# A change to a kernel

A Trainium2 kernel in raw Bass for eight cores. Each change is traced through the code before it is run; then its result is given, and at the end why.

## The inputs

From the reference program:

~~~python
D_MODEL = 2048
BATCH = 32
SEQ = 256
DEPTH = 2
DEC_BATCH = 4
DEC_SEQ = 1024
PAST_LEN = 256
GRID_W = 64
N_BRANCH = 4
BRANCH_W = D_MODEL // 2
QK_NOPE = 128
QK_ROPE = 64
V_HEAD = 128
N_HEADS = BRANCH_W // V_HEAD
Q_LORA = 512
KV_LORA = 256
ROPE_BASE = 10000.0
Q_BLOCK = 128
SHORT_K = 3
POOL_WINDOWS = (2, 4, 8, 16)
POOL_GROUPS = 4
POOL_GW = BRANCH_W // POOL_GROUPS
CONF_K = 31
EPS = 1e-6
SEG_SIZES = (Q_LORA, KV_LORA + QK_ROPE, BRANCH_W,
             BRANCH_W, BRANCH_W, BRANCH_W, BRANCH_W,
             BRANCH_W, BRANCH_W,
             2 * BRANCH_W, BRANCH_W,
             N_BRANCH * D_MODEL)
IN_COLS = Q_LORA + KV_LORA + QK_ROPE + 10 * BRANCH_W + N_BRANCH * D_MODEL
kernel_name = "hybrid_mla_conv_pool_conformer_diffusion_step"
def setup_inputs(seed: int = 0) -> dict:
    key = jax.random.key(seed)
    ks = jax.random.split(key, 26)
    f32 = jnp.float32
    nrm = lambda k, shape, s: jax.random.normal(k, shape, f32) * s
    D, W = D_MODEL, BRANCH_W
    return {
        'x_prompt': nrm(ks[0], (BATCH, SEQ, D), 1.0),
        'x_sample': nrm(ks[1], (DEC_BATCH, DEC_SEQ, D), 1.0),
        'cache_kv': nrm(ks[2], (DEC_BATCH, DEPTH, PAST_LEN, KV_LORA + QK_ROPE), 1.0),
        'c': nrm(ks[3], (DEC_BATCH, D), 1.0),
        'c_ctx': nrm(ks[4], (D,), 1.0),
        'w_ada': nrm(ks[5], (DEPTH, D, 3 * D), 0.5 * D ** -0.5),
        'b_ada': nrm(ks[6], (DEPTH, 3 * D), 0.02),
        'norm_w': 1.0 + nrm(ks[7], (DEPTH, D), 0.05),
        'w_in': nrm(ks[8], (DEPTH, D, IN_COLS), D ** -0.5),
        'q_norm_w': 1.0 + nrm(ks[9], (DEPTH, Q_LORA), 0.05),
        'w_qb': nrm(ks[10], (DEPTH, Q_LORA, N_HEADS * (QK_NOPE + QK_ROPE)), Q_LORA ** -0.5),
        'kv_norm_w': 1.0 + nrm(ks[11], (DEPTH, KV_LORA), 0.05),
        'w_kvb': nrm(ks[12], (DEPTH, KV_LORA, N_HEADS * (QK_NOPE + V_HEAD)), KV_LORA ** -0.5),
        'conv3_w': nrm(ks[13], (DEPTH, SHORT_K, W), SHORT_K ** -0.5),
        'conv3_b': nrm(ks[14], (DEPTH, W), 0.02),
        'pool_w': nrm(ks[15], (DEPTH, POOL_GROUPS, POOL_GW, POOL_GW), POOL_GW ** -0.5),
        'pool_scale': 1.0 + nrm(ks[16], (DEPTH, W), 0.05),
        'dw_w': nrm(ks[17], (DEPTH, CONF_K, W), CONF_K ** -0.5),
        'dw_b': nrm(ks[18], (DEPTH, W), 0.02),
        'cln_w': 1.0 + nrm(ks[19], (DEPTH, W), 0.05),
        'cln_b': nrm(ks[20], (DEPTH, W), 0.02),
        'w_bproj': nrm(ks[21], (DEPTH, N_BRANCH, W, D), W ** -0.5),
        'w_out': nrm(ks[22], (DEPTH, D, D), D ** -0.5),
        'final_norm_w': 1.0 + nrm(ks[23], (D,), 0.05),
    }
~~~

## The kernel

This version passes the check below. Parts that the changes do not touch are left out, as marked.

~~~python
import contextlib
import numpy as np
import concourse.bass as bass
import concourse.mybir as mybir
from concourse.bass_utils import run_bass_kernel_spmd
F32, BF16 = mybir.dt.float32, mybir.dt.bfloat16
AF = mybir.ActivationFunctionType
ALU = mybir.AluOpType
AX = mybir.AxisListType
D = 2048
W = 1024
EPS = 1e-6
# ... lines 13 to 29 left out
TG = (1024, 512)
ORDER = ((0, 0), (0, 1), (1, 0), (1, 1))
SC = 192.0 ** -0.5
KB = 1024
# ... lines 34 to 38 left out
        self.at = {}
        self.plan = plan.get(name, {}) if plan else None
    def up(self, key, by=1):
        assert key not in self.at, (self.name, key)
        self.n += by
        self.at[key] = self.n
        return self.sem, by
# ... lines 46 to 53 left out
    def wait_ge(self, sig, key):
        v = sig.value(key)
        if self.had.get(sig.name, 0) < v:
            self.h.wait_ge(sig.sem, v)
            self.had[sig.name] = v
# ... lines 59 to 62 left out
def build_program(plan=None):
    nc = bass.Bass("TRN2", target_bir_lowering=False)
    di = lambda n, s, dt=F32: nc.dram_tensor(n, s, dt, kind="ExternalInput").ap()
    do = lambda n, s: nc.dram_tensor(n, s, F32, kind="ExternalOutput").ap()
    xin = [di("x0", [D, TG[0]]), di("x1", [D, TG[1]])]
# ... lines 68 to 90 left out
    scr = [[nc.dram_tensor(f"scr{l}_{g}", [D, TG[g]], F32, kind="Internal").ap() for g in range(2)] for l in range(2)]
    wcopy = [nc.dram_tensor(f"wcopy{l}", [NCOPY, 128, 2048], BF16, kind="Internal").ap() for l in range(2)]
    with contextlib.ExitStack() as es:
# ... lines 94 to 113 left out
        S = lambda n: Signal(nc, es, n, plan)
        pe_tile, act_tile, dve_tile = S("pe_tile"), S("act_tile"), S("dve_tile")
        NW = 11
        w_in_slot = [S(f"w_slot{i}") for i in range(NW)]
# ... lines 118 to 130 stand in the diff
        pe, act, dve, pool, sp = (Engine(h) for h in (nc.tensor, nc.scalar, nc.vector, nc.gpsimd, nc.sync))
        HT, YA, YB, YC, YD, WR, SCR = (k * KB for k in (0, 32, 48, 64, 80, 96, 140))
        YS = (YA, YB, YC, YD)
        def vw(off, dt, n, p0=0, parts=128):
            if dt == BF16:
                return arena[p0:p0 + parts, off // 4:(off + 2 * n) // 4].bitcast(BF16)
            return arena[p0:p0 + parts, off // 4:off // 4 + n]
        def ch(off, dt, n, c, t0=0, t1=None, p0=0, parts=128):
            t1 = n if t1 is None else t1
            sz = 2 if dt == BF16 else 4
            return vw(off + (c * n + t0) * sz, dt, t1 - t0, p0, parts)
# ... lines 142 to 159 left out
        GS = [G(0), G(1)]
# ... lines 161 to 164 left out
        rv_v = lambda th: vw(SCR + 36 * KB + th * 2 * KB, F32, 512)
        krv_v = lambda th: vw(SCR + 8 * KB + th * 2 * KB, F32, 512)
        rope_v = lambda i: vw(YD + i * 4 * KB, F32, 1024)
        wsw_v = lambda: vw(SCR + 12 * KB, BF16, 4096)
# ... lines 169 to 175 stand in the diff
        ksw_v = lambda: vw(SCR + 52 * KB, BF16, 2048)
# ... lines 177 to 192 stand in the diff
        upb_o = lambda i: YB + 9216 + i * 2304
        dg_v = lambda i, k: vw(YC + i * 6 * KB + k * 256, BF16, 128)
        sgb_v = lambda i, t0, t1: vw(SCR + 32 * KB + (i % 2) * 4 * KB + t0 * 4, F32, t1 - t0)
        lsum_v = lambda k, th: vw(SCR + 40 * KB + (k * 2 + th) * 2 * KB, F32, 512)
# ... lines 197 to 202 left out
        gbs_v = lambda c, t0, t1: vw(SCR + 40 * KB + (c % 2) * 4 * KB + t0 * 4, F32, t1 - t0)
# ... lines 204 to 209 left out
        etmp_v = lambda ns, e: vw(SCR + 23040 + e * 128, F32, ns * 8).rearrange("p (s e) -> p s e", e=8)
        pooled_v = lambda g, gi, cc, *t: ch(SCR + 24 * KB + (gi % 2) * 4 * KB, BF16, TG[g], cc, *t)
        gcs_v = lambda g, cc, *t: ch(SCR + 32 * KB, F32, TG[g], cc, *t)
# ... lines 213 to 233 stand in the diff
            return amod[l][:, g * 16 + k:g * 16 + k + 1]
        def gate_c(l, g, k):
            return modT[l][:, (32 + k) * 2 + g:(32 + k) * 2 + g + 1]
        def padv(off, gs, d, th=None):
# ... lines 238 to 271 left out
        ADA_STEPS = [(0, nb) for nb in range(8, 12)] + [(1, nb) for nb in range(12)]
        def ada_tick(l, g, n):
            return ADA_STEPS[n] if (l, g) == (0, 0) else None
# ... lines 275 to 283 stand in the diff
            steps = 8 * gs.NH
            return f1 + (fn - f1) * m // steps, f1 + (fn - f1) * (m + 1) // steps
        def ga_parts(gs):
            return (4, 8, 16) if gs.GEN else (2, 5, 8)
        NEXT = {(0, 0): (0, 1), (0, 1): (1, 0), (1, 0): (1, 1), (1, 1): None}
        def pe_program():
# ... lines 290 to 308 left out
            def wt(wkey):
# ... lines 310 to 313 left out
                pe.wait_ge(w_in_slot[n % NW], wkey)
# ... lines 315 to 347 left out
            def square_sum(src, made, key, freed):
                pe.wait_ge(*made)
                b = claim(key, act_tile, freed)
                group(bk(b), [(ones, src)], key)
# ... lines 352 to 444 left out
            def attention(l, g):
                gs = GS[g]
                it, nkt, Lk = gs.items, gs.nkt, gs.Lk
# ... lines 448 to 474 left out
                def values(i):
# ... lines 476 to 484 left out
                    buf = (i // gs.QB) % 2
# ... lines 486 to 496 left out
            def branch_d(l, g):
# ... lines 498 to 517 left out
                stage1(0)
                for c in range(8):
# ... lines 520 to 526 stand in the diff
                    b = claim(key, act_tile, (l, g, "mean", th))
                    group(bk(b), [(ones, lsum_v(0, th))], key)
# ... lines 529 to 531 left out
            def b_units(l, g, c, names):
                for name in names:
                    for th in range(GS[g].NH):
                        proj(l, g, name, c, th, "dve" if name == "xc" else "act")
            def branch_b(l, g):
                for c in range(8):
# ... lines 538 to 544 stand in the diff
                gs = GS[g]
                def stage1(name, c):
# ... lines 547 to 568 left out
            def merge(l, g):
                gs = GS[g]
                for j in range(16):
# ... lines 572 to 575 left out
                    for th in range(gs.NH):
                        sl = (th * 512, th * 512 + 512)
                        for i in (0, 1, 3, 2):
                            ng, nb = wl[i // 2][i % 2], wl[i // 2][2]
# ... lines 580 to 586 left out
                            pe.wait_ge(dve_tile, (l, g, "ydone") if i == 2 else (l, g, "yb", 7))
# ... lines 588 to 590 left out
            def output(l, g):
                gs = GS[g]
                nxt = NEXT[(l, g)]
                pe.wait_ge(dve_tile, (l, g, "mg", 15, gs.NH - 1))
                for j in range(16):
                    w = wt(("wout", l, g, j))
                    wv = wslot(w).rearrange("p (k m) -> p k m", k=16)
                    for th in range(gs.NH):
                        n = j * gs.NH + th
# ... lines 600 to 618 stand in the diff
                pe.wait_ge(dve_tile, (l, g, "hT"))
                low_rank(l, g)
# ... lines 621 to 627 left out
        def pool_program():
            place, came = {}, {}
            def copy_out(n):
# ... lines 631 to 634 left out
                size = weight_source(wkey)[1]
                place[(l, what)] = sum(1 for q in place if q[0] == l)
# ... lines 637 to 642 stand in the diff
                    old = worder[n - NW]
                    pool.wait_ge(pe_tile, w_last[n - NW])
                    if old[0] != "ada" and old[2] == 0:
                        pool.wait_ge(w_copied[n % NW], old)
                if wkey[0] != "ada" and wkey[2] == 1:
                    what = (wkey[1], (wkey[0],) + wkey[3:])
                    pool.wait_ge(w_copied[came[what] % NW], worder[came[what]])
                    src = wcopy[wkey[1]][place[what]][:, 0:size]
                pool.h.dma_start(out=wslot(n)[:, 0:size], in_=src).then_inc(*w_in_slot[n % NW].up(wkey, 16))
                if n >= 5:
                    copy_out(n - 5)
        def act_program():
            a = act.h
            def own():
                act.wait_all(act_tile)
            def evict(out, key, func=AF.Copy, scale=1.0, parts=128, n=512, done=None):
                act.wait_ge(pe_tile, key)
                a.activation(out=out, in_=bk(bank_of[key], 0, n, parts), func=func, scale=scale).then_inc(*act_tile.up(done or key))
            def norm_apply(l, g, m):
                k, th = m % 16, m // 16
                act.wait_ge(dve_tile, (l, g, "nx", m))
                a.activation(out=hT_v(g, k, th * 512, th * 512 + 512), in_=nx_v(l, g, m), func=AF.Identity,
                             bias=shift_c(l, g, k), scale=scale_c(l, g, k)).then_inc(*act_tile.up((l, g, "na", m)))
# ... lines 666 to 671 left out
            def low_rank(l, g):
                gs = GS[g]
                f0, f1, fn = ga_parts(gs)
                prev = ORDER[ORDER.index((l, g)) - 1] if (l, g) != ORDER[0] else None
# ... lines 676 to 679 left out
                act.wait_ge(dve_tile, (l, g, "hT"))
                if prev:
                    act.wait_ge(pe_tile, prev + ("o", 16 * GS[prev[1]].NH - 1))
# ... lines 683 to 738 left out
                if gs.GEN:
                    for c in range(3):
                        act.wait_ge(d_cache[c], (l, g))
# ... lines 742 to 745 left out
                for h in range(8):
                    for k0 in range(0, gs.LK, 512):
                        m = min(512, gs.LK - k0)
                        if h == 0 and k0 == 0:
                            act.wait_ge(d_kvo[2], (l, g))
# ... lines 751 to 759 left out
            def attention(l, g):
                gs = GS[g]
                it, nkt, Lk = gs.items, gs.nkt, gs.Lk
                n_it = len(it)
                own()
                for c in range(2):
                    act.wait_ge(d_kvo[c], (l, g))
# ... lines 767 to 774 stand in the diff
                    j = i - 3
# ... lines 776 to 782 stand in the diff
                        n8 = min(8, nkt)
                        qi = it[j][4]
                        a.activation(out=PT_v(g, buf, 0, n8, qi * 128, qi * 128 + 128), in_=bkb(bank_of[key], n8 * 128).rearrange("p (k q) -> p k q", k=n8),
                                     func=AF.Copy).then_inc(*act_tile.up((l, g, "pc", j, 0)))
            def branch_d(l, g):
# ... lines 788 to 802 left out
                def stage2(c):
                    for th in range(gs.NH):
# ... lines 805 to 811 left out
                        a.activation(out=lsq_v(n), in_=bk(bank_of[key]), func=AF.Square, bias=pcol(l, "dwb", c)).then_inc(*act_tile.up((l, g, "lsq", c, th)))
                act.wait_ge(dve_tile, (l, g, "attend"))
                act.wait_ge(pe_tile, (l, g, "po", len(gs.items) - 1))
                own()
                stage1(0)
                for c in range(8):
                    if c + 1 < 8:
                        stage1(c + 1)
# ... lines 820 to 825 stand in the diff
                    act.wait_ge(dve_tile, (l, g, "var", th))
                    a.activation(out=rstd_v(th), in_=rstd_v(th), func=AF.Sqrt, bias=epsT[:], scale=1.0).then_inc(*act_tile.up((l, g, "sd", th)))
            def b_gate(l, g, c):
                if c >= 2:
                    act.wait_ge(dve_tile, (l, g, "yb", c - 2))
                for th in range(GS[g].NH):
                    evict(bgs_v(c, th * 512, th * 512 + 512), (l, g, "bg", c, th))
            def ln_apply(l, g, c):
                gs = GS[g]
                for th in range(gs.NH):
                    n = c * gs.NH + th
                    act.wait_ge(dve_tile, (l, g, "lx", c, th))
                    a.activation(out=lt_v(n), in_=lt_v(n), func=AF.Silu, bias=pcol(l, "clnb", c), scale=pcol(l, "clnw", c)).then_inc(
                        *act_tile.up((l, g, "ls", c, th)))
            def branch_b(l, g):
                gs = GS[g]
                act.wait_ge(pe_tile, (l, g, "l2", gs.NH - 1))
# ... lines 843 to 849 stand in the diff
                    if c >= 1:
# ... lines 851 to 856 stand in the diff
                own()
# ... lines 858 to 870 left out
                def evict(out, key, func=AF.Copy, sp_in=False):
                    act.wait_ge(pe_tile, key)
                    src = bk(bank_of[key])
                    a.activation(out=out, in_=hv(src) if sp_in else src, func=func).then_inc(*act_tile.up(key))
# ... lines 875 to 881 left out
            def merge(l, g):
                gs = GS[g]
                n = 0
                for j in range(16):
                    for th in range(gs.NH):
                        for i in (0, 1, 3, 2):
                            if n >= 8:
# ... lines 889 to 894 stand in the diff
                act.wait_ge(pe_tile, (l, g, "mbp", 15, gs.NH - 1, 2))
                own()
                for n in range(16 * gs.NH):
                    act.wait_ge(dve_tile, (l, g, "o", n))
# ... lines 899 to 914 stand in the diff
            act.wait_ge(dve_tile, "eps")
            for m in range(32):
                k, th = m % 16, m // 16
                act.wait_ge(d_x[k], (0, 0, k))
# ... lines 919 to 922 left out
                a.activation(out=xsq_v(m) if k > 0 else xs2_v(th), in_=nx_v(0, 0, m), func=AF.Square).then_inc(*act_tile.up((0, 0, "xsq", m)))
# ... lines 924 to 930 left out
            act_tile.at[(0, 0, "hT")] = act_tile.n
# ... lines 932 to 940 left out
        def dve_program():
            d = dve.h
            def own():
                dve.wait_all(dve_tile)
            def tt_(out, x, y, op, key):
                d.tensor_tensor(out=out, in0=x, in1=y, op=op).then_inc(*dve_tile.up(key))
            def evict(out, key, scale=None, parts=128, n=512):
                dve.wait_ge(pe_tile, key)
                src = bk(bank_of[key], 0, n, parts)
                if scale is None:
                    d.tensor_copy(out=out, in_=src).then_inc(*dve_tile.up(key))
                else:
                    d.tensor_scalar(out=out, in0=src, scalar1=scale, scalar2=None, op0=ALU.mult).then_inc(*dve_tile.up(key))
            def ada_row(la, nb, i):
                key = ("ada", la, nb)
                dve.wait_ge(pe_tile, key + (3,))
                if 2 <= i < 8:
                    dve.wait_ge(pe_tile, ("adat", 0, ADA_FIRST[i - 2]))
                d.tensor_copy(out=brow_v(i), in_=bk(bank_of[key], parts=2)).then_inc(*dve_tile.up(key))
            def ada_col(la, nb):
                key = ("adat", la, nb)
                dve.wait_ge(pe_tile, key)
                tt_(modT[la][:, nb * 8:nb * 8 + 8], bk(bank_of[key], 0, 8), baT[la][:, nb * 8:nb * 8 + 8], ALU.add, key)
                if 4 <= nb < 8:
                    own()
                    q = nb - 4
                    mv = modT[la][:].rearrange("p (c j) -> p j c", j=2)
                    for cnd in range(2):
                        d.scalar_tensor_tensor(out=amod[la][:, cnd * 16 + 4 * q:cnd * 16 + 4 * q + 4], in0=mv[:, cnd, 16 + 4 * q:20 + 4 * q], scalar=1.0,
                                               in1=pvs[la][:, PV["normw"] + 4 * q:PV["normw"] + 4 * q + 4], op0=ALU.add, op1=ALU.mult).then_inc(
                            *dve_tile.up(("am", la, cnd, q)))
                    dve_tile.at[("mod", la, q)] = dve_tile.n
            def norm_scale(l, g, m):
                th = m // 16
                dve.wait_ge(d_x[m % 16], (l, g, m if l + g else m % 16))
                xv = nx_v(l, g, m)
                tt_(xv, xv, rs_v(th * 512, th * 512 + 512), ALU.mult, (l, g, "nx", m))
            def invert(v, made, key):
                dve.wait_ge(act_tile, made)
                d.reciprocal(out=v, in_=v).then_inc(*dve_tile.up(key))
# ... lines 981 to 992 left out
            def low_rank(l, g):
                gs = GS[g]
                n = 0
# ... lines 996 to 1002 stand in the diff
                if gs.GEN:
                    wk = worder.index(("kpe", l, g))
                    dve.wait_ge(w_in_slot[wk % NW], ("kpe", l, g))
# ... lines 1006 to 1113 left out
            def attention(l, g):
                gs = GS[g]
                it, nkt, Lk = gs.items, gs.nkt, gs.Lk
# ... lines 1117 to 1120 left out
                for i in range(n_it + 5):
                    if i < n_it:
                        dve.wait_ge(pe_tile, (l, g, "S", i))
# ... lines 1124 to 1145 left out
                    if 0 <= j < n_it and nkt > 8:
                        key = (l, g, "pt", j, 8)
                        qi = it[j][4]
                        prev = (j // gs.QB) * gs.QB - 1 - gs.QB
                        if prev >= 0:
                            dve.wait_ge(pe_tile, (l, g, "po", prev))
# ... lines 1152 to 1162 left out
                dve.wait_ge(pe_tile, (l, g, "po", len(gs.items) - 1))
# ... lines 1164 to 1244 left out
            def branch_b(l, g):
# ... lines 1246 to 1249 left out
                for c in range(8):
                    ad = ada_tick(l, g, 8 + c)
# ... lines 1252 to 1257 stand in the diff
                        dve.wait_ge(pe_tile, key)
                        dve.wait_ge(act_tile, (l, g, "cg", c, th))
                        tt_(padv(cxp_o, gs, 0, th), hv(bk(bank_of[key])), hv(cgs_v(th * 512, th * 512 + 512)), ALU.mult, key)
# ... lines 1261 to 1266 left out
                    d.tensor_scalar(out=av, in0=padv(cxp_o, gs, -1), scalar1=pcol(l, "c3w", c * 3), scalar2=pcol(l, "c3b", c), op0=ALU.mult, op1=ALU.add).then_inc(
                        *dve_tile.up((l, g, "c30", c)))
                    own()
                    d.scalar_tensor_tensor(out=av, in0=padv(cxp_o, gs, 0), scalar=pcol(l, "c3w", c * 3 + 1), in1=av, op0=ALU.mult, op1=ALU.add).then_inc(
                        *dve_tile.up((l, g, "c31", c)))
                    own()
                    d.scalar_tensor_tensor(out=av, in0=padv(cxp_o, gs, 1), scalar=pcol(l, "c3w", c * 3 + 2), in1=av, op0=ALU.mult, op1=ALU.add).then_inc(
# ... lines 1274 to 1277 left out
                    dve.wait_ge(act_tile, (l, g, "gb", c, gs.NH - 1))
                    tt_(acc, acc, bgs_v(c, 0, gs.T), ALU.mult, (l, g, "yb0", c))
                    own()
                    tt_(y_v(g, 1, c), acc, gbs_v(c, 0, gs.T), ALU.mult, (l, g, "yb", c))
            def branch_c(l, g):
# ... lines 1283 to 1288 stand in the diff
                for i in range(3):
                    d.memset(vw(bufA_o(i), F32, gs.NWP), 0.0).then_inc(*dve_tile.up((l, g, "az", i)))
                d.memset(vw(bufB_o, F32, 2 * gs.NWP if gs.GEN else gs.NWP), 0.0).then_inc(*dve_tile.up((l, g, "bz")))
                if not gs.GEN:
                    d.memset(vw(bufC_o, F32, gs.NWP), 0.0).then_inc(*dve_tile.up((l, g, "bz2")))
                dve_tile.at[(l, g, "cinit")] = dve_tile.n
                N = gs.NWP
                def stage2(c):
# ... lines 1297 to 1314 left out
                    dve.wait_ge(d_invc, (l, g))
# ... lines 1316 to 1336 left out
                dve_tile.at[(l, g, "ydone")] = dve_tile.n
            def merge(l, g):
                gs = GS[g]
                n = 0
                for j in range(16):
                    for th in range(gs.NH):
# ... lines 1343 to 1348 left out
                        tt_(sg_v(n), sg_v(n), sg_v(n + 1), ALU.add, (l, g, "ma", j, th))
                        tt_(sg_v(n + 2), sg_v(n + 2), sg_v(n + 3), ALU.add, (l, g, "mb", j, th))
                        own()
                        tt_(mg_v(g, j, th * 512, th * 512 + 512), sg_v(n), sg_v(n + 2), ALU.add, (l, g, "mg", j, th))
# ... lines 1353 to 1358 stand in the diff
                N = 16 * gs.NH
                own()
                def add_square(n):
                    th = n % gs.NH
                    dve.wait_ge(act_tile, (l, g, "osq", n))
                    if n >= gs.NH:
                        own()
                        tt_(os2_v(th), os2_v(th), osq_v(n), ALU.add, (l, g, "oadd", n))
                for n in range(N):
# ... lines 1368 to 1387 stand in the diff
                        norm_scale(*nxt, m)
                add_square(N - 1)
# ... lines 1390 to 1396 stand in the diff
                dve.wait_ge(d_fx[m % 8], m)
                xv = fx_v(m)
                d.scalar_tensor_tensor(out=xv, in0=xv, scalar=fnwT[:, k:k + 1], in1=rs_v(th * 512, th * 512 + 512), op0=ALU.mult, op1=ALU.mult).then_inc(
                    *dve_tile.up(("fy", m)))
            d.memset(epsT[:], EPS).then_inc(*dve_tile.up("eps"))
            for k in range(10):
                dve.wait_ge(d_const[k], "c")
            def first_adds(m0, m1):
                for m in range(m0, m1):
                    k, th = m % 16, m // 16
                    if k == 0:
                        continue
                    dve.wait_ge(act_tile, (0, 0, "xsq", m))
                    own()
                    tt_(xs2_v(th), xs2_v(th), xsq_v(m), ALU.add, (0, 0, "xadd", m))
                    if k == 15:
                        dve_tile.at[(0, 0, "xs2", th)] = dve_tile.n
# ... lines 1414 to 1439 stand in the diff
                attention(l, g)
                branch_d(l, g)
# ... lines 1442 to 1447 left out
            for n in range(16):
                yv = yo_v(1, 1, n)
                d.scalar_tensor_tensor(out=yv, in0=yv, scalar=fnwT[:, n:n + 1], in1=rs_v(0, 512), op0=ALU.mult, op1=ALU.mult).then_inc(*dve_tile.up(("fz", n)))
        def sp_program():
            s = sp.h
            def part(dram, k, th):
                return dram[k * 128:(k + 1) * 128, th * 512:(th + 1) * 512]
            def norm_load(l, g, m):
                k, th = m % 16, m // 16
                if l == 0:
                    src = part(xin[g], k, th)
# ... lines 1459 to 1467 stand in the diff
                if gs.GEN:
                    sp.wait_ge(act_tile, (l, g, "hT"))
                    sp.wait_ge(dve_tile, (l, g, "hT"))
                    for i in range(2):
                        s.dma_start(out=rope_v(i), in_=rope[i]).then_inc(*d_rope[i].up((l, g), 16))
                    sp.wait_ge(dve_tile, (l, g, "qz"))
                    s.dma_start(out=qTp_v(g, 0, 0, 8 * 1024, 64, 4), in_=qsel).then_inc(*d_mask[0].up((l, g), 16))
                    sp.wait_ge(dve_tile, (l, g, "kz"))
                    s.dma_start(out=kpT_v(0, 1280, 64, 4), in_=kmask).then_inc(*d_mask[1].up((l, g), 16))
                for th in range(gs.NH):
                    sp.wait_ge(act_tile, (l, g, "kpf", th))
                s.dma_start(out=kv_os[g][l, 256:320, :], in_=kpf_v(0, gs.T)).then_inc(*d_kvo[2].up((l, g), 16))
                if gs.GEN:
                    for th in range(gs.NH):
                        sp.wait_ge(pe_tile, (l, g, "qsum", th))
                    sp.wait_ge(dve_tile, (l, g, "kadd", 1))
                    for c in range(3):
                        out = cv_v(c) if c < 2 else cv_v(2, 64)
                        s.dma_start(out=out, in_=cache[l, c * 128:min(320, c * 128 + 128), :]).then_inc(*d_cache[c].up((l, g), 16))
                for c in range(2):
                    for th in range(gs.NH):
                        sp.wait_ge(dve_tile, (l, g, "kn", c, th))
                    s.dma_start(out=kv_os[g][l, c * 128:(c + 1) * 128, :], in_=ckv_v(g, c)).then_inc(*d_kvo[c].up((l, g), 16))
            def invc_load(l, g):
                n = 64 * GS[g].nseq
                if (l, g) != ORDER[0]:
                    sp.wait_ge(dve_tile, ORDER[ORDER.index((l, g)) - 1] + ("ydone",))
                s.dma_start(out=icT[:, 0:n], in_=bass.AP(invcs[g].tensor, 0, [[0, 128], [1, n]])).then_inc(*d_invc.up((l, g), 16))
            def final_load(m):
# ... lines 1497 to 1503 stand in the diff
                s.dma_start(out=part(youts[0], m // 2, m % 2), in_=fx_v(m)).then_inc(*d_fy[m % 8].up(m, 16))
            def output(l, g):
                gs = GS[g]
                nxt = NEXT[(l, g)]
                N = 16 * gs.NH
                xs = xin[g] if l == 0 else scr[0][g]
# ... lines 1510 to 1547 stand in the diff
                s.dma_start(out=out, in_=src).then_inc(*d_const[k].up("c", 16))
            for k in range(16):
                s.dma_start(out=ch(YA, F32, 1024, k), in_=xin[0][k * 128:(k + 1) * 128, :]).then_inc(*d_x[k].up((0, 0, k), 16))
            for l, g in ORDER:
                low_rank(l, g)
                invc_load(l, g)
                if (l, g) == (1, 1):
                    for th in range(2):
                        sp.wait_ge(dve_tile, (1, 0, "rsr", th))
                    for m in range(8):
                        final_load(m)
                    for m in range(32):
# ... lines 1560 to 1565 stand in the diff
                s.dma_start(out=part(youts[1], n, 0), in_=yo_v(1, 1, n)).then_inc(*d_last.up(n, 16))
            sp.wait_ge(d_last, 15)
            for m in range(24, 32):
                sp.wait_ge(d_fy[m % 8], m)
            for l, g in ORDER:
                for c in range(3):
                    sp.wait_ge(d_kvo[c], (l, g))
        pe_program()
        pool_program()
# ... lines 1575 to 1581 stand in the diff
    build_program()
    return build_program(build_program.plan)
# ... lines 1584 to 1707 left out
~~~

## The check

Each version is built for the chip and then run in the instruction-level simulator with its race detector on. The run must end, and the outputs must be finite and agree with the reference within bounds. A version can fail by a data race, a semaphore race, a deadlock, NaN or inf, wrong values, a read of memory that it has not written, or a refusal by the build. The simulator fills memory that was never written with NaN and refuses most reads of bytes that still belong to an earlier tile. The race detector takes semaphore waits and drains, with what follows from them, as order. Queue order serves between TensorE's matmuls and transposes, except in the row-tile case below; on another engine it does not order a compute instruction's write after an earlier compute instruction's read, whatever the distance. It also counts as data races, when nothing orders them, two engines on one PSUM bank and 32-partition quadrant, reads included; two matmuls from different row tiles of one tiling mode into one bank and quadrant; and two Pool instructions in which different Q7 cores both read or both write the same 16 partitions, the cores being counted from each operand's start partition. A wait on an engine's compute instruction covers its earlier compute instructions. Most reads of SBUF or PSUM bytes last written under another tensor's name are refused, padding included.

## Change 1, to the kernel above

~~~diff
--- before.py
+++ after.py
@@ -118,13 +118,14 @@
         w_copied = [S(f"w_copied{i}") for i in range(NW)]
         d_const = [S(f"d_const{i}") for i in range(10)]
         d_x = [S(f"d_x{i}") for i in range(16)]
+        d_xs = [S(f"d_xs{i}") for i in range(4)]
         d_rope = [S(f"d_rope{i}") for i in range(2)]
         d_mask = [S(f"d_mask{i}") for i in range(2)]
         d_cache = [S(f"d_cache{i}") for i in range(3)]
         d_kvo = [S(f"d_kvo{i}") for i in range(3)]
         d_invc = S("d_invc")
-        d_res = [S(f"d_res{i}") for i in range(16)]
-        d_yo = [S(f"d_yo{i}") for i in range(6)]
+        d_res = [S(f"d_res{i}") for i in range(12)]
+        d_yo = [S(f"d_yo{i}") for i in range(8)]
         d_fx = [S(f"d_fx{i}") for i in range(8)]
         d_fy = [S(f"d_fy{i}") for i in range(8)]
         d_last = S("d_last")
@@ -169,7 +170,7 @@
         t_v = lambda n: vw(SCR + 48 * KB + (n % 2) * 2 * KB, F32, 512)
         qTn_v = lambda g, h, *t: ch(YB, BF16, TG[g], h, *t)
         qTp_v = lambda g, h, t0, t1, p0=0, parts=64: ch(YC, BF16, TG[g], h, t0, t1, p0, parts)
-        ckv_v = lambda g, c, *t: ch(YD + 8 * KB, F32, TG[g], c, *t)
+        ckv_v = lambda g, c, *t: ch(YD + 8 * KB if g == 0 else YC + 8 * KB, F32, TG[g], c, *t)
         ckb_v = lambda g, c, *t: ch(SCR + 42 * KB + 512, BF16, GS[g].LK, c, *t)
         kpT_v = lambda t0, t1, p0=0, parts=64: vw(SCR + 40 * KB + 2 * t0, BF16, t1 - t0, p0, parts)
         kpf_v = lambda t0, t1: vw(SCR + t0 * 4, F32, t1 - t0, 0, 64)
@@ -177,16 +178,16 @@
         cv_v = lambda c, parts=128: vw(SCR + 28 * KB + c * KB, F32, 256, 0, parts)
         kTn_v = lambda g, h, *t: ch(SCR, BF16, GS[g].LK, h, *t)
         V_v = lambda kt, t0, t1: ch(SCR + 20 * KB, BF16, W, kt, t0, t1)
-        P_v = lambda i, n: vw(SCR + 43 * KB + 512 + (i % 5) * 2560, BF16, n)
+        P_v = lambda i, n: vw(SCR + 42 * KB + 512 + (i % 4) * 2560, BF16, n)
         y_v = lambda g, b, c, *t: ch(YS[b], BF16, TG[g], c, *t)
-        hT_v = lambda g, k, *t: ch(HT, BF16, TG[g], k, *t)
+        hT_v = lambda g, k, *t: ch(HT, BF16, 1024, k, *t) if g == 0 else ch((YA if k < 8 else YD) + 8 * KB, BF16, 512, k % 8, *t)
         def PT_v(g, buf, k0, k1, t0, t1):
             n = GS[g].QB * 128
             if k0 >= 8:
-                v = vw(YD + 8 * KB + buf * 2 * KB, BF16, 2 * n).rearrange("p (k q) -> p k q", q=n)
+                v = vw(SCR + 52 * KB + 512 + buf * 2 * KB, BF16, 2 * n).rearrange("p (k q) -> p k q", q=n)
                 return v[:, k0 - 8:k1 - 8, t0:t1]
             nk = min(8, GS[g].nkt)
-            v = vw(YD + (0 if GS[g].GEN else buf * nk * n * 2), BF16, nk * n).rearrange("p (k q) -> p k q", q=n)
+            v = vw(YD + buf * nk * n * 2, BF16, nk * n).rearrange("p (k q) -> p k q", q=n)
             return v[:, k0:k1, t0:t1]
         vv_v = lambda g, c, *t: ch(SCR, F32, TG[g], c, *t)
         up_o = lambda i: YB + i * 4608
@@ -213,21 +214,19 @@
         mg_v = lambda g, j, *t: ch(SCR, BF16, TG[g], j, *t)
         sg_v = lambda n: vw(SCR + 40 * KB + (n % 8) * 2 * KB, F32, 512)
         rs_v = lambda t0, t1: vw(SCR + 57 * KB + t0 * 4, F32, t1 - t0)
-        xres_v = lambda n: vw(YA + (n % 16) * 2 * KB, F32, 512)
-        yo_v = lambda l, g, n: vw(YC + (n if (l, g) == (1, 1) else n % 6) * 2 * KB, F32, 512)
+        xres_v = lambda n: vw(YA + (n % 12) * 2 * KB if n % 12 < 4 else YB + (n % 12 - 4) * 2 * KB, F32, 512)
+        yo_v = lambda l, g, n: vw(YC + (n if (l, g) == (1, 1) else n % 8) * 2 * KB, F32, 512)
         os2_v = lambda th: vw(SCR + 32 * KB + th * 2 * KB, F32, 512)
         osq_v = lambda n: vw(SCR + 36 * KB + (n % 2) * 2 * KB, F32, 512)
-        nsq_v = lambda n: vw(HT + 16 * KB + (n % 2) * 2 * KB, F32, 512)
-        ns2_v = lambda: vw(HT + 20 * KB, F32, 512)
+        nsq_v = lambda m: vw(SCR + 32 * KB + (m % 4) * 2 * KB, F32, 512)
+        ns2_v = lambda: vw(SCR + 59 * KB, F32, 512)
         xs2_v = lambda th: vw(SCR + 16 * KB + th * 2 * KB, F32, 512)
         xsq_v = lambda n: vw(SCR + 8 * KB + (n % 4) * 2 * KB, F32, 512)
         fx_v = lambda m: vw(HT + 16 * KB + (m % 8) * 2 * KB, F32, 512)
         def nx_v(l, g, m):
             if (l, g) == (0, 0):
                 return ch(YA, F32, 1024, m % 16, (m // 16) * 512, (m // 16) * 512 + 512)
-            if (l, g) == (0, 1):
-                return vw(YD + m * 2 * KB if m < 8 else SCR + 40 * KB + (m - 8) * 2 * KB, F32, 512)
-            return vw(SCR + 40 * KB + (m % 8) * 2 * KB, F32, 512)
+            return vw((SCR + 16 * KB if g == 0 else SCR + 40 * KB) + (m % 8) * 2 * KB, F32, 512)
         def shift_c(l, g, k):
             return modT[l][:, k * 2 + g:k * 2 + g + 1]
         def scale_c(l, g, k):
@@ -275,9 +274,7 @@
         ADA_FIRST = (0, 4, 1, 5, 2, 6, 3, 7)
         def norm_pieces(nxt, n):
             if nxt == (0, 1):
-                return (2 * (n - 20), 2 * (n - 20) + 1) if 20 <= n < 28 else ()
-            if nxt == (1, 0):
-                return (2 * n, 2 * n + 1)
+                return (n - 6,) if 6 <= n < 22 else ()
             return (n // 2,) if nxt == (1, 1) and n % 2 == 0 else ()
         def ga_share(gs, m):
             f0, f1, fn = ga_parts(gs)
@@ -520,7 +517,9 @@
                     if c + 1 < 8:
                         stage1(c + 1)
                     stage2(c)
-                b_units(l, g, 0, ("bg", "gb"))
+                b_units(l, g, 0, ("bg",))
+                b_units(l, g, 1, ("bg",))
+                b_units(l, g, 0, ("gb", "cg"))
                 for th in range(gs.NH):
                     pe.wait_ge(dve_tile, (l, g, "ls2", 7, th))
                     key = (l, g, "l1", th)
@@ -538,7 +537,7 @@
                     a = ada_tick(l, g, 8 + c)
                     if a:
                         ada(*a)
-                    b_units(l, g, c, ("cg", "xc") if c == 0 else ("bg", "gb", "cg", "xc"))
+                    b_units(l, g, c, ("xc",) if c == 0 else ("gb", "cg", "xc") if c == 1 else ("bg", "gb", "cg", "xc"))
                     if a:
                         ada_turn(*a, 16 + c)
             def branch_c(l, g):
@@ -600,19 +599,18 @@
                         key = (l, g, "o", n)
                         b = claim(key, dve_tile, key)
                         group(bk(b), [(wv[:, k, :], mg_v(g, k, th * 512, th * 512 + 512)) for k in range(16)], key)
-                        if nxt == (0, 1) and n == 18:
+                        if nxt == (0, 1) and n == 2:
                             square_sum(ns2_v(), (dve_tile, (0, 1, "ns2")), (0, 1, "nsum", 0), (0, 1, "nrt", 0))
                     w_last[w] = key
             pe.wait_ge(act_tile, "cond")
             for k in range(6):
                 pe.wait_ge(d_const[k], "c")
+            for th in range(2):
+                square_sum(xs2_v(th), (dve_tile, (0, 0, "xs2", th)), (0, 0, "nsum", th), (0, 0, "nrt", th))
             for i, nb in enumerate(ADA_FIRST):
                 ada(0, nb)
                 if i > 0:
                     ada_turn(0, ADA_FIRST[i - 1], i - 1)
-                if i == 5:
-                    for th in range(2):
-                        square_sum(xs2_v(th), (dve_tile, (0, 0, "xs2", th)), (0, 0, "nsum", th), (0, 0, "nrt", th))
             ada_turn(0, ADA_FIRST[7], 7)
             for l, g in ORDER:
                 pe.wait_ge(act_tile, (l, g, "hT"))
@@ -637,6 +635,7 @@
                 came[(l, what)] = n
                 pool.wait_ge(w_in_slot[n % NW], wkey)
                 pool.h.dma_start(out=wcopy[l][place[(l, what)]][:, 0:size], in_=wslot(n)[:, 0:size]).then_inc(*w_copied[n % NW].up(wkey, 16))
+            pool.wait_ge(d_x[11], (0, 0, 11))
             for n, wkey in enumerate(worder):
                 src, size = weight_source(wkey)
                 if n >= NW:
@@ -767,8 +766,8 @@
                 for i in range(n_it + 3):
                     if i < n_it:
                         act.wait_ge(dve_tile, (l, g, "mx", i))
-                        if i >= 5:
-                            act.wait_ge(pe_tile, (l, g, "pt", i - 5, 8 if nkt > 8 else 0))
+                        if i >= 4:
+                            act.wait_ge(pe_tile, (l, g, "pt", i - 4, 8 if nkt > 8 else 0))
                         b = bank_of[(l, g, "S", i)]
                         a.activation(out=P_v(i, Lk), in_=psum[:, b * 512:b * 512 + Lk], func=AF.Exp, bias=smax[:, i % 8:i % 8 + 1],
                                      accum_out=ssum[:, i % 8:i % 8 + 1]).then_inc(*act_tile.up((l, g, "exp", i)))
@@ -776,7 +775,7 @@
                     if 0 <= j < n_it:
                         key = (l, g, "pt", j, 0)
                         buf = (j // gs.QB) % 2
-                        prev = (j // gs.QB) * gs.QB - 1 - (0 if gs.GEN else gs.QB)
+                        prev = (j // gs.QB) * gs.QB - 1 - gs.QB
                         if prev >= 0:
                             act.wait_ge(pe_tile, (l, g, "po", prev))
                         act.wait_ge(pe_tile, key)
@@ -820,6 +819,7 @@
                     stage2(c)
                 own()
                 b_gate(l, g, 0)
+                b_gate(l, g, 1)
                 for th in range(gs.NH):
                     act.wait_ge(pe_tile, (l, g, "l1", th))
                     a.activation(out=mean_v(th), in_=bk(bank_of[(l, g, "l1", th)]), func=AF.Copy, scale=1.0 / W).then_inc(*act_tile.up((l, g, "mean", th)))
@@ -843,7 +843,10 @@
                 own()
                 for c in range(8):
                     ln_apply(l, g, c)
-                    if c >= 1:
+                    if (l, g) == (0, 1):
+                        for m in range(4 * c, 4 * c + 4):
+                            norm_apply(1, 0, m)
+                    if c >= 2:
                         b_gate(l, g, c)
                     for th in range(gs.NH):
                         evict(gbs_v(c, th * 512, th * 512 + 512), (l, g, "gb", c, th), AF.Silu)
@@ -851,6 +854,8 @@
                         act.wait_ge(dve_tile, (l, g, "xc", c - 1, gs.NH - 1))
                     for th in range(gs.NH):
                         evict(cgs_v(th * 512, th * 512 + 512), (l, g, "cg", c, th))
+                if (l, g) == (0, 1):
+                    act_tile.at[(1, 0, "hT")] = act_tile.n
             def branch_c(l, g):
                 gs = GS[g]
                 act.wait_ge(dve_tile, (l, g, "cinit"))
@@ -889,6 +894,9 @@
                                 act.wait_ge(dve_tile, (l, g, "mgs", n - 8))
                             evict(sg_v(n), (l, g, "mgt", j, th, i), AF.Sigmoid)
                             n += 1
+                    if (l, g) == (0, 0):
+                        act.wait_ge(d_xs[j % 4], j)
+                        a.activation(out=ns2_v() if j == 0 else nsq_v(j), in_=nsq_v(j), func=AF.Square).then_inc(*act_tile.up((0, 1, "nsq", j)))
             def output(l, g):
                 gs = GS[g]
                 nxt = NEXT[(l, g)]
@@ -899,16 +907,11 @@
                     if n >= gs.NH + 2:
                         act.wait_ge(dve_tile, (l, g, "oadd", n - 2))
                     a.activation(out=osq_v(n) if n >= gs.NH else os2_v(n), in_=yo_v(l, g, n), func=AF.Square).then_inc(*act_tile.up((l, g, "osq", n)))
-                    if nxt == (0, 1) and n < 16:
-                        act.wait_ge(d_x[n % 16], (0, 1, n))
-                        if n >= 3:
-                            act.wait_ge(dve_tile, (0, 1, "nadd", n - 2))
-                        a.activation(out=nsq_v(n) if n > 0 else ns2_v(), in_=nx_v(0, 1, n), func=AF.Square).then_inc(*act_tile.up((0, 1, "nsq", n)))
-                    if nxt == (0, 1) and n == 18:
+                    if nxt == (0, 1) and n == 3:
                         root(rs_v(0, 512), (0, 1, "nsum", 0), (0, 1, "nrt", 0), D)
                     for m in norm_pieces(nxt, n):
                         norm_apply(*nxt, m)
-                if nxt:
+                if nxt and nxt[1] == 1:
                     act_tile.at[nxt + ("hT",)] = act_tile.n
             act.wait_ge(d_const[6], "c")
             a.activation(out=cond_b[:], in_=cond_f[:], func=AF.Silu).then_inc(*act_tile.up("cond"))
@@ -996,7 +999,7 @@
                 prev = ORDER[ORDER.index((l, g)) - 1] if (l, g) != ORDER[0] else None
                 if prev:
                     dve.wait_ge(pe_tile, prev + ("o", 16 * GS[prev[1]].NH - 1))
-                    for k in range(6):
+                    for k in range(8):
                         dve.wait_ge(d_yo[k], prev + ("last",))
                 dve.wait_ge(act_tile, (l, g, "hT"))
                 own()
@@ -1252,6 +1255,9 @@
                     if ad:
                         ada_row(*ad, 16 + c)
                     ln_apply(l, g, c)
+                    if (l, g) == (0, 1):
+                        for m in range(4 * c, 4 * c + 4):
+                            norm_scale(1, 0, m)
                     own()
                     for th in range(gs.NH):
                         key = (l, g, "xc", c, th)
@@ -1283,6 +1289,9 @@
                 gs = GS[g]
                 own()
                 dve.wait_ge(act_tile, (l, g, "cg", 7, gs.NH - 1))
+                if (l, g) == (0, 1):
+                    dve.wait_ge(act_tile, (1, 0, "na", 31))
+                    dve_tile.at[(1, 0, "hT")] = dve_tile.n
                 if (l, g) == (1, 1):
                     for m in range(24, 32):
                         dve.wait_ge(d_fy[m % 8], m)
@@ -1353,6 +1362,11 @@
                         for i in range(4):
                             dve_tile.at[(l, g, "mgs", n + i)] = dve_tile.n
                         n += 4
+                    if (l, g) == (0, 0) and j > 0:
+                        dve.wait_ge(act_tile, (0, 1, "nsq", j))
+                        own()
+                        tt_(ns2_v(), ns2_v(), nsq_v(j), ALU.add, (0, 1, "nadd", j))
+                        dve_tile.at[(0, 1, "ns2")] = dve_tile.n
             def output(l, g):
                 gs = GS[g]
                 nxt = NEXT[(l, g)]
@@ -1368,20 +1382,15 @@
                     j, th = n // gs.NH, n % gs.NH
                     key = (l, g, "o", n)
                     dve.wait_ge(pe_tile, key)
-                    if n >= 6 and (l, g) != (1, 1):
-                        dve.wait_ge(d_yo[n % 6], (l, g, n - 6))
-                        dve.wait_ge(act_tile, (l, g, "osq", n - 6))
-                    dve.wait_ge(d_res[n % 16], (l, g, n))
+                    if n >= 8 and (l, g) != (1, 1):
+                        dve.wait_ge(d_yo[n % 8], (l, g, n - 8))
+                        dve.wait_ge(act_tile, (l, g, "osq", n - 8))
+                    dve.wait_ge(d_res[n % 12], (l, g, n))
                     d.scalar_tensor_tensor(out=yo_v(l, g, n), in0=bk(bank_of[key]), scalar=gate_c(l, g, j), in1=xres_v(n), op0=ALU.mult, op1=ALU.add).then_inc(
                         *dve_tile.up(key))
                     if n >= 1:
                         add_square(n - 1)
-                    if nxt == (0, 1) and 1 <= n < 17 and n - 1 > 0:
-                        dve.wait_ge(act_tile, (0, 1, "nsq", n - 1))
-                        own()
-                        tt_(ns2_v(), ns2_v(), nsq_v(n - 1), ALU.add, (0, 1, "nadd", n - 1))
-                        dve_tile.at[(0, 1, "ns2")] = dve_tile.n
-                    if nxt == (0, 1) and n == 19:
+                    if nxt == (0, 1) and n == 4:
                         invert(rs_v(0, 512), (0, 1, "nrt", 0), (0, 1, "nrs"))
                         own()
                     for m in norm_pieces(nxt, n):
@@ -1390,7 +1399,7 @@
                 for th in range(gs.NH):
                     dve_tile.at[(l, g, "os2", th)] = dve_tile.n
                 dve_tile.at[(l, g, "odone")] = dve_tile.n
-                if nxt:
+                if nxt and nxt[1] == 1:
                     dve_tile.at[nxt + ("hT",)] = dve_tile.n
             def final(m):
                 k, th = m // 2, m % 2
@@ -1414,26 +1423,26 @@
             def first_scales(m0, m1):
                 for m in range(m0, m1):
                     norm_scale(0, 0, (m % 2) * 16 + m // 2)
-            for i, nb in enumerate(ADA_FIRST):
-                if i < 5:
-                    first_adds(i * 7, min(32, i * 7 + 7))
-                if i == 6:
-                    for th in range(2):
-                        invert(rs_v(th * 512, th * 512 + 512), (0, 0, "nrt", th), (0, 0, "nrs", th))
-                    own()
-                    first_scales(0, 16)
-                if i == 7:
-                    first_scales(16, 32)
-                ada_row(0, nb, i)
-                if i > 0:
-                    ada_col(0, ADA_FIRST[i - 1])
-            ada_col(0, ADA_FIRST[7])
-            own()
-            for q in range(4):
+            def first_apply(q):
+                own()
                 for th in range(2):
                     for k in range(4 * q + 2, 4 * q + 4):
                         d.tensor_scalar(out=hT_v(0, k, th * 512, th * 512 + 512), in0=nx_v(0, 0, th * 16 + k), scalar1=scale_c(0, 0, k), scalar2=shift_c(0, 0, k),
                                         op0=ALU.mult, op1=ALU.add).then_inc(*dve_tile.up((0, 0, "na", th * 16 + k)))
+            first_adds(0, 32)
+            for th in range(2):
+                invert(rs_v(th * 512, th * 512 + 512), (0, 0, "nrt", th), (0, 0, "nrs", th))
+            own()
+            for i, nb in enumerate(ADA_FIRST):
+                ada_row(0, nb, i)
+                if i > 0:
+                    ada_col(0, ADA_FIRST[i - 1])
+                if i < 4:
+                    first_scales(8 * i, 8 * i + 8)
+                elif i < 7:
+                    first_apply((0, 1, 2)[i - 4] if i < 6 else 2)
+            ada_col(0, ADA_FIRST[7])
+            first_apply(3)
             dve_tile.at[(0, 0, "hT")] = dve_tile.n
             for l, g in ORDER:
                 low_rank(l, g)
@@ -1459,9 +1468,9 @@
                 else:
                     src = part(scr[0][g], k, th)
                     n = k * GS[g].NH + th
-                    sp.wait_ge(d_yo[n % 6], (0, g, n))
-                    if m >= 8:
-                        sp.wait_ge(act_tile, (l, g, "na", m - 8))
+                    sp.wait_ge(d_yo[n % 8], (0, g, n))
+                if m >= 8:
+                    sp.wait_ge(act_tile, (l, g, "na", m - 8))
                 s.dma_start(out=nx_v(l, g, m), in_=src).then_inc(*d_x[m % 16].up((l, g, m), 16))
             def low_rank(l, g):
                 gs = GS[g]
@@ -1497,7 +1506,7 @@
                 k, th = m // 2, m % 2
                 if m >= 8:
                     sp.wait_ge(d_fy[m % 8], m - 8)
-                sp.wait_ge(d_yo[m % 6], (1, 0, m))
+                sp.wait_ge(d_yo[m % 8], (1, 0, m))
                 s.dma_start(out=fx_v(m), in_=part(scr[1][0], k, th)).then_inc(*d_fx[m % 8].up(m, 16))
             def final_store(m):
                 sp.wait_ge(dve_tile, ("fy", m))
@@ -1510,38 +1519,27 @@
                 sp.wait_ge(pe_tile, (l, g, "mbp", 15, gs.NH - 1, 2))
                 sp.wait_ge(dve_tile, (l, g, "mg", 15, gs.NH - 1))
                 def res_load(n):
-                    if n >= 16:
-                        sp.wait_ge(dve_tile, (l, g, "o", n - 16))
+                    if n >= 12:
+                        sp.wait_ge(dve_tile, (l, g, "o", n - 12))
                     if l == 1:
-                        sp.wait_ge(d_yo[n % 6], (0, g, n))
-                    s.dma_start(out=xres_v(n), in_=part(xs, n // gs.NH, n % gs.NH)).then_inc(*d_res[n % 16].up((l, g, n), 16))
-                for n in range(4):
+                        sp.wait_ge(d_yo[n % 8], (0, g, n))
+                    s.dma_start(out=xres_v(n), in_=part(xs, n // gs.NH, n % gs.NH)).then_inc(*d_res[n % 12].up((l, g, n), 16))
+                NX = 16 if nxt and nxt[1] == 1 else 0
+                for n in range(8):
                     res_load(n)
-                NX = 0 if nxt is None else 16 * GS[nxt[1]].NH
-                if nxt == (0, 1):
-                    ahead = NX
-                else:
-                    ahead = min(NX, 8)
-                done = 0
-                for m in range(min(ahead, 8)):
+                for m in range(min(NX, 6)):
                     norm_load(*nxt, m)
-                    done += 1
-                for n in range(4, 12):
-                    res_load(n)
-                    if done < ahead:
-                        norm_load(*nxt, done)
-                        done += 1
                 for n in range(N):
-                    if n + 12 < N:
-                        res_load(n + 12)
+                    if n + 8 < N:
+                        res_load(n + 8)
                     if (l, g) != (1, 1):
                         sp.wait_ge(dve_tile, (l, g, "o", n))
-                        s.dma_start(out=part(scr[l][g], n // gs.NH, n % gs.NH), in_=yo_v(l, g, n)).then_inc(*d_yo[n % 6].up((l, g, n), 16))
-                    for m in norm_pieces(nxt, n):
-                        if done < NX:
-                            norm_load(*nxt, done)
-                            done += 1
-                for k in range(6):
+                        s.dma_start(out=part(scr[l][g], n // gs.NH, n % gs.NH), in_=yo_v(l, g, n)).then_inc(*d_yo[n % 8].up((l, g, n), 16))
+                    if NX:
+                        for m in norm_pieces(nxt, n):
+                            if m + 6 < NX:
+                                norm_load(*nxt, m + 6)
+                for k in range(8):
                     d_yo[k].at[(l, g, "last")] = d_yo[k].n
             for k, (out, src) in enumerate(((ones_t[:], consts), (identb[:], eye), (id2[:], eye2), (baT[0][:], b_ada[0]), (baT[1][:], b_ada[1]),
                                             (fnwT[:], fnw), (cond_f[:], condT), (pvs[0][:], pvec[0]), (pvs[1][:], pvec[1]), (flagT[:], flag))):
@@ -1560,6 +1558,18 @@
                         final_store(m)
                         if m + 8 < 32:
                             final_load(m + 8)
+                if (l, g) == (0, 0):
+                    sp.wait_ge(dve_tile, (0, 0, "ydone"))
+                    for j in range(16):
+                        if j >= 4:
+                            sp.wait_ge(dve_tile, (0, 1, "nadd", max(1, j - 4)))
+                        s.dma_start(out=nsq_v(j), in_=part(xin[1], j, 0)).then_inc(*d_xs[j % 4].up(j, 16))
+                if (l, g) == (0, 1):
+                    sp.wait_ge(pe_tile, (l, g, "po", len(GS[g].items) - 1))
+                    for th in range(2):
+                        sp.wait_ge(dve_tile, (0, 0, "rsr", th))
+                    for m in range(32):
+                        norm_load(1, 0, m)
                 output(l, g)
             for n in range(16):
                 sp.wait_ge(dve_tile, ("fz", n))
@@ -1575,7 +1585,7 @@
         act_program()
         dve_program()
         sp_program()
-        sigs = [pe_tile, act_tile, dve_tile, d_invc, d_last] + w_in_slot + w_copied + d_const + d_x + d_rope + d_mask + d_cache + d_kvo + d_res + d_yo + d_fx + d_fy
+        sigs = [pe_tile, act_tile, dve_tile, d_invc, d_last] + w_in_slot + w_copied + d_const + d_x + d_xs + d_rope + d_mask + d_cache + d_kvo + d_res + d_yo + d_fx + d_fy
         build_program.plan = {q.name: q.at for q in sigs}
     return nc
 def program():
~~~

### Trace

1. Hunks, in order.
- Signals: `d_xs` (4) is new, `d_res` goes from 16 to 12, `d_yo` from 6 to 8.
- Views: `ckv_v` for g=1 moves to YC+8K. `P_v` has 4 slots from SCR+42.5K. `hT_v` for g=1 moves to YA+8K and YD+8K. `PT_v` is double-buffered in YD, with its tail at SCR+52.5K.
- Views: `xres_v` (12 slots) lies in YA and YB, `yo_v` has 8 slots in YC, `nsq_v` is at SCR+32K, `ns2_v` at SCR+59K, `nx_v` at SCR+16K or SCR+40K.
- `norm_pieces`: new indices for (0,1), none for (1,0).
- PE: `bg` 0, `bg` 1, `gb` 0 and `cg` 0 come before the layer-norm sums; `branch_b` is trimmed to match. The first square sums precede `ada`; `nsum` moves to n==2.
- Pool: one wait on `d_x[11]`.
- ACT: exp reuse is i-4, `b_gate(1)` comes early, the (1,0) norm is applied in `branch_b` of (0,1), the (0,1) squares run in merge.
- DVE: matching moves; the start-up is reordered.
- SP: loads move into the main loop, `res_load` runs 8 ahead.

2. SCR space in attention at g=0. `kpT_v` covers 1280 bf16 from SCR+40K, ending at 42.5K. `P_v` starts there: 4 x 2560 bytes = 10K, ending at 52.5K. The `PT_v` tail starts there, two buffers of 2K, ending at 56.5K, below `rs_v` at 57K. Slot reuse at i=4 waits on `"pt", i - 4`, which matches `i % 4`. P overlays `ckb_v` (42.5K to 47.5K), but the exp sits behind `"mx"`, which is behind PE's S group. The PE code that reads `ckb_v` is left out.

3. `PT_v` main part in YD: with QB=4 (from the 2K tail), one buffer is 8x512x2 = 8K, so buffer 1 is YD+8K to 16K, over `ckv_v` of g=0. ACT attention begins with `act.wait_ge(d_kvo[c], (l, g))` for both chunks, so the store has read those bytes. The reuse wait `prev = (j // gs.QB) * gs.QB - 1 - gs.QB` is right for two buffers.

4. `ckv_v` at g=1: 2x512x4 = 4K from YC+8K; `qTp_v` ends at YC+8K. The previous `yo_v` slots 4 and 5 lay there; DVE waits `d_yo[k]` for 8 k. Whether ACT writes `ckv_v` before it sees that wait is in lines left out.

5. Output. `xres_v` slots 0 to 3 fill YA 0 to 8K, slots 4 to 11 fill YB; `hT_v` for (0,1) starts at YA+8K. `yo_v` at n=8 waits `d_yo[0]` for n=0 and `osq` 0. `res_load(12)` at n=4 waits `("o", 0)`. The norm load for m=8 waits `na` 0, which ACT reaches at n=6; SP issues it at n=8. No cycle.

6. Merge squares of (0,0). `mg_v` ends at SCR+32K, so nsq slots at 32K to 40K are clear, after `ydone`. j=4 waits `nadd` 1, which covers ACT's square of slot 0, because DVE had waited on `nsq` 1. j=15 waits `nadd` 11, the last reader of slot 3. The last `"ns2"` value is read by PE at n==2. ACT takes the root at n==3 and DVE inverts at n==4; neither holds up group 2. This closes.

7. The (1,0) norm during (0,1). `nx_v` is SCR+16K to 32K; `vv_v` for g=1 ends at 16K, and V is released by the wait on `po`. SP load m=8 waits `na` 0, ACT at c=0. At c=2 DVE scales 8 to 11, whose loads need only `na` 0 to 3. HT is free because `hT_v` for g=1 has left it. Key `(0, 0, "rsr", th)` is made in lines left out.

8. PSUM order around the layer norm at (0,0), NH=2. PE claims, in order: bg0 (2), bg1 (2), gb0 (2), cg0 (2), then l1 and l2 for each th (4; the l2 claim is in left-out lines), then in `branch_b` at c=0 `ada(*a)`. PSUM has 8 banks, as the Trainium skill's PSUM page states. The first eight claims take all eight. Who frees each? ACT runs `b_gate(l, g, 0)`, `b_gate(l, g, 1)` before the means, so the four bg banks come free and serve l1_0, l2_0, l1_1, l2_1. `claim` is not printed; oldest-bank order is the natural reading of it.

9. Next claim: `ada` at c=0. `ada_tick(0, 0, 8)` gives ADA_STEPS[8], that is (1, 4), so the tick is real. The eight claims before it are gb0 (2), cg0 (2) and the four sums. The oldest bank is gb0 th=0. What frees it? ACT's `evict(gbs_v(...), (l, g, "gb", c, th), AF.Silu)` at c=0, which stands after `ln_apply(l, g, 0)`. That ACT call begins with `act.wait_ge(dve_tile, (l, g, "lx", c, th))`.

10. Who makes `lx` 0? DVE's `ln_apply(l, g, c)` in its `branch_b`, and before it at c=0 DVE runs `ada_row(*ad, 16 + c)`, beginning `dve.wait_ge(pe_tile, key + (3,))`, the end of this same ada group. So PE waits for ACT's gb0 evict, ACT for DVE's lx 0, DVE for PE's ada. Each queue is in order on its engine, so nothing gets past.

11. Is this cycle in the old order too? Old claims before ada: bg0 (2), gb0 (2), four sums, eight in all; ada then took bg0 th=0, freed by `b_gate(0)` ahead of the means. No cycle there. The old cg0 th=1 took the gb0 th=0 bank, but it stood after ada, so DVE could go on. The change added exactly four claims (bg1, cg0) ahead of the sums, two of whose pairs ACT cannot free before `lx`. Could ada take another bank? The l1 and l2 banks may be free by then, so only a claim that searches for those, or a bank reserved for ada, avoids it. A smaller rotation makes it worse: with six banks l2 would itself meet gb0.

12. Start-up. DVE runs all `first_adds` before its first `ada_row`; PE does the square sums first. ACT's squares depend only on `d_x`. `first_apply` at q=0 comes after i=4; `ADA_FIRST` is (0, 4, 1, ...), so columns 0 and 4 are ready by i=2. q=1 at i=5 needs 1 and 5, ready by i=4; q=2 at i=6 needs 2 and 6, and `ada_col(0, 6)` runs at i=6 just before. The repeat expression gives q=0, 1, 2, each once. This holds.

13. Weighing. The memory moves trace clean where printed; the ckv writer in step 4 and the `rsr` key stay unseen. The bank cycle in steps 8 to 10 would occur on every schedule in the first pass over (0,0), and depends only on claims taking the oldest of eight banks. The forecast is a hang of PE, ACT and DVE at the first ada tick of `branch_b`.

Verdict before the run: it deadlocks (chance of passing: 30 in 100).

### Result

The version deadlocked.

~~~text
DeadlockException: Deadlock detected!
simulate(): machine quiescent with 5 timeline(s) still parked — deadlock:
  Core 0: DVE waits for PE, PE waits for ACT, ACT waits for DVE.
  Core 0: DVE is stuck at I-36334 (EventSemaphore, just before kernel.py:962): pe_tile (Sem100) is 476 and must be >= 480. PE I-4069 (Matmult, kernel.py:335) would add 1, but comes 5 instructions after I-4064, where PE is stuck; 1950 more instructions would add to it.
  Core 0: PE is stuck at I-4064 (EventSemaphore, just before kernel.py:335): act_tile (Sem101) is 340 and must be >= 343. ACT I-31393 (Activation, kernel.py:838) would add 1, but comes 1 instruction after I-31392, where ACT is stuck; 1435 more instructions would add to it.
  Core 0: ACT is stuck at I-31392 (EventSemaphore, just before kernel.py:838): dve_tile (Sem102) is 670 and must be >= 673. DVE I-36335 (TensorCopy, kernel.py:962) would add 1, but comes 1 instruction after I-36334, where DVE is stuck; 2718 more instructions would add to it.
  Core 0: SP is stuck at I-42455 (EventSemaphore, just before kernel.py:1566): dve_tile (Sem102) is 670 and must be >= 894. DVE I-36335 (TensorCopy, kernel.py:962) would add 1, but comes 1 instruction after I-36334, where DVE is stuck; 2718 more instructions would add to it.
  Core 0: PL is stuck at I-27854 (EventSemaphore, just before kernel.py:650): pe_tile (Sem100) is 476 and must be >= 477. PE I-4069 (Matmult, kernel.py:335) would add 1, but comes 5 instructions after I-4064, where PE is stuck; 1950 more instructions would add to it.
~~~

## Trying a fix

Steps 8 to 10 found it. PE at 340 of 343 on `act_tile` fits two `ls` and `gb` 0, half 0; ACT is parked before its `ln_apply` activation at line 838; DVE's 476 of 480 is the ada wait. Making `lx` 0 before `ada_row` supplies the missing order and keeps the early `bg` and `cg`.

~~~diff
--- before.py
+++ after.py
@@ -1253,7 +1253,7 @@
                 for c in range(8):
                     ad = ada_tick(l, g, 8 + c)
+                    ln_apply(l, g, c)
                     if ad:
                         ada_row(*ad, 16 + c)
-                    ln_apply(l, g, c)
                     if (l, g) == (0, 1):
                         for m in range(4 * c, 4 * c + 4):
~~~

DVE now makes `lx` 0 without the ada group, ACT evicts `gb` 0, PE gets its bank, and DVE then copies the row. The next claims meet `gb` and `cg` 0, which ACT frees without an `xc`, so the rotation closes. The left-out body of DVE's `ln_apply` likely needs nothing of ada. The larger risk is a second fault in the moved buffers, whose neighbours are partly unprinted, or in the (1,0) norm. Chance of passing: 66 in 100.

The patched version passed the check.

The run confirms the swap cures the cycle in the simulator (not run on a chip), and that the moved buffers and the (1,0) norm pass with it. The forecast guessed at the left-out body of DVE's `ln_apply`; the pass bears it out. No wait is added and no part of the change is lost; the copy of the ada row only comes later in its chunk. Putting `cg` 0 back behind the ada group on PE would take part of the change back.

## Why change 1 failed

The rule comes from code and message: each engine passes its waits in order, so a claim must not fall on a bank whose evict needs work that stands behind that claim. In the passing kernel only bg 0 and gb 0 preceded the sums, so `ada` took a bank that `b_gate(l, g, 0)` had freed before the means. A chip would hang too: the Trainium skill's page on debugging hangs names unsatisfiable semaphore waits as a cause (not run).

The trace in hindsight. The forecast was right, and by the real cause. Steps 8 to 10 decided it.

Step 11 is false where it says of the added claims (bg1, cg0) "two of whose pairs ACT cannot free before `lx`". It is one pair, cg0: `b_gate(l, g, 1)` frees bg1 before the means, and gb0 was claimed there before the change. Its "only a claim that searches for those, or a bank reserved for ada, avoids it" is too narrow as well: the patched version leaves the claims alone and moves DVE's `ada_row` behind `ln_apply`. Step 12 is also too strong in "ACT's squares depend only on `d_x`": the printed `act.wait_ge(dve_tile, "eps")` stands before them. That wait is harmless here, since DVE's memset needs nothing from ACT.

Steps 8 and 9 guessed the oldest-bank order of the unprinted `claim`; the 343 fits it, and so does the pass. Steps 4 and 7 left the `ckv_v` writer and the `rsr` key to left-out lines. The deadlock did not decide them, but the patched version keeps both and passes.

To carry over. When a change moves matmul groups earlier in a kernel whose PSUM banks are claimed in rotation, recount which earlier group each later claim falls on. Then check that the evict of that group needs nothing, on any engine, that itself waits for the claim.
